# A change to a kernel

A Trainium2 kernel in raw Bass. Each change is traced through the code before it is run; then its result is given, and at the end why.

## The inputs

From the reference program:

~~~python
D_MODEL = 2048
BATCH = 1
SEQ = 256
DEPTH = 2
DEC_BATCH = 8
DEC_SEQ = 4
PAST_LEN = 2048
PAGE_SIZE = 128
N_MIXERS = 2
N_HG = (DEPTH + 1) // 2
N_GLA = DEPTH // 2
HG_KEY = 128
HG_HEADS = D_MODEL // HG_KEY
HG_VAL = D_MODEL // HG_HEADS
HG_DIM = HG_HEADS * HG_KEY
GLA_HEADS = 4
GLA_KEY_DIM = D_MODEL // 2
GLA_VAL_DIM = D_MODEL
GLA_KEY = GLA_KEY_DIM // GLA_HEADS
GLA_VAL = GLA_VAL_DIM // GLA_HEADS
GLA_RANK = 16
GLA_GATE_NORM = 16.0
GLA_IN = 2 * GLA_KEY_DIM + 2 * GLA_VAL_DIM + GLA_RANK
D_FF = 4 * D_MODEL
CHUNK = 64
ALPHA = (2.0 * DEPTH) ** 0.25
BETA = (8.0 * DEPTH) ** -0.25
EPS = 1e-5
kernel_name = "hgrn2_gla_adaln_deepnorm_step"
_drawn_inputs = setup_inputs
def setup_inputs(seed: int = 0) -> dict:
    key = jax.random.key(seed)
    ks = jax.random.split(key, 32)
    nrm = lambda k, shape, s: jax.random.normal(k, shape, jnp.float32) * s
    d_sc = D_MODEL ** -0.5
    hg_w_in = jnp.concatenate([
        nrm(ks[0], (N_HG, D_MODEL, HG_DIM), d_sc),
        nrm(ks[1], (N_HG, D_MODEL, HG_DIM), d_sc),
        nrm(ks[2], (N_HG, D_MODEL, HG_DIM), d_sc * BETA),
        nrm(ks[3], (N_HG, D_MODEL, HG_DIM), d_sc)], -1)
    gla_w_in = jnp.concatenate([
        nrm(ks[4], (N_GLA, D_MODEL, GLA_KEY_DIM), d_sc),
        nrm(ks[5], (N_GLA, D_MODEL, GLA_KEY_DIM), d_sc),
        nrm(ks[6], (N_GLA, D_MODEL, GLA_VAL_DIM), d_sc * BETA),
        nrm(ks[7], (N_GLA, D_MODEL, GLA_VAL_DIM), d_sc),
        nrm(ks[8], (N_GLA, D_MODEL, GLA_RANK), d_sc)], -1)
    return {
        "x_prompt": nrm(ks[9], (BATCH, SEQ, D_MODEL), 1.0),
        "x_sample": nrm(ks[10], (DEC_BATCH, DEC_SEQ, D_MODEL), 1.0),
        "state_hgrn": nrm(ks[11], (N_HG, DEC_BATCH, HG_HEADS, HG_KEY, HG_VAL), 0.5),
        "state_gla": nrm(ks[12], (N_GLA, DEC_BATCH, GLA_HEADS, GLA_KEY, GLA_VAL), 0.5),
        "c_prompt": nrm(ks[13], (BATCH, D_MODEL), 1.0),
        "c_sample": nrm(ks[14], (DEC_BATCH, D_MODEL), 1.0),
        "w_ada": nrm(ks[15], (DEPTH, D_MODEL, 6 * D_MODEL), d_sc * 0.5),
        "b_ada": nrm(ks[16], (DEPTH, 6 * D_MODEL), 0.02),
        "ln_w": 1.0 + nrm(ks[17], (DEPTH, 2, D_MODEL), 0.02),
        "ln_b": nrm(ks[18], (DEPTH, 2, D_MODEL), 0.02),
        "hg_w_in": hg_w_in,
        "hg_lb_raw": nrm(ks[19], (N_HG, HG_DIM), 0.5),
        "hg_norm_w": 1.0 + nrm(ks[20], (N_HG, HG_DIM), 0.02),
        "hg_w_out": nrm(ks[21], (N_HG, HG_DIM, D_MODEL), HG_DIM ** -0.5 * BETA),
        "gla_w_in": gla_w_in,
        "gla_w_gk2": nrm(ks[22], (N_GLA, GLA_RANK, GLA_KEY_DIM), GLA_RANK ** -0.5),
        "gla_b_gk": nrm(ks[23], (N_GLA, GLA_KEY_DIM), 0.1),
        "gla_norm_w": 1.0 + nrm(ks[24], (N_GLA, GLA_VAL_DIM), 0.02),
        "gla_w_out": nrm(ks[25], (N_GLA, GLA_VAL_DIM, D_MODEL), GLA_VAL_DIM ** -0.5 * BETA),
        "w_up": nrm(ks[26], (DEPTH, D_MODEL, D_FF), d_sc),
        "w_down": nrm(ks[27], (DEPTH, D_FF, D_MODEL), D_FF ** -0.5 * BETA),
    }
def setup_inputs(seed=0):
    import zlib
    import numpy as np
    out = dict(_drawn_inputs(seed))
    spreads = {}
    factors = {'hg_norm_w': 8.0, 'gla_norm_w': 8.0}
    for name, (base, spread) in spreads.items():
        noise = np.random.default_rng([zlib.crc32(name.encode()), seed]).standard_normal(out[name].shape)
        drawn = base * np.exp(spread * noise) if base else spread * noise
        out[name] = __import__('jax').numpy.asarray(drawn.astype(out[name].dtype))
    for name, factor in factors.items():
        out[name] = (out[name] * factor).astype(out[name].dtype)
    return out
~~~

## The kernel

This version passes the check below. Parts that the changes do not touch are left out, as marked.

~~~python
import numpy as np
import concourse.bass as bass
from concourse import mybir
F32 = mybir.dt.float32
F32R = mybir.dt.float32r
U8 = mybir.dt.uint8
ALU = mybir.AluOpType
ACT = mybir.ActivationFunctionType
P = 128
D = 2048
KB = D // P
TP, NB, TB = 256, 8, 4
TS = NB * TB
T = TP + TS
NSEQ = 1 + NB
DEPTH = 2
# ... lines 17 to 24 left out
RING = 8
# ... lines 26 to 28 left out
class Stage:
    def __init__(self, before, iters, steps, ada=None, emptied_by="", lead=0, opening=None, first=0):
        self.first = first
        self.before, self.iters, self.steps, self.lead = before, iters, steps, lead
# ... lines 33 to 57 left out
    def items(self, n):
        return self.opening if isinstance(n, int) and n == self.first else self.order
    def tile(self, n, g):
        return self.w0 + (n - self.first) * self.steps + g
# ... lines 62 to 66 left out
        return sum(count for t, count in self.ada.items() if t < s)
    def emptied(self, n, p):
        e = self.emptied_by[p]
        return e, self.emptied0[e] + (n - self.first) * self.emptied_by.count(e) + self.emptied_by[:p + 1].count(e)
    def bank(self, p):
        return 2 * ((self.p0 + p) % 2)
# ... lines 73 to 75 left out
        st, p = self, p - 2
# ... lines 77 to 86 left out
    def ring(self, n, kind, i):
        if isinstance(n, int) and n == self.first and (kind, i) in self.opening_place:
            r = self.r0 + self.opening_place[(kind, i)]
            return r % RING, r // RING + 1
        pos = self.place[(kind, i)] if (kind, i) in self.place else self.per + i - self.steps
        r = self.r0 + self.extra + pos
        if isinstance(n, int):
            r += (n - self.first) * self.per
            return r % RING, r // RING + 1
        return r % RING, r // RING + 1 + (n - self.first) * (self.per // RING)
    def evicted(self, n, at):
        st, at = self, at - RING
# ... lines 99 to 112 left out
def lead_tiles(chunk, first=0, last=KB):
# ... lines 114 to 122 left out
MLP_LEAD = (first_weights(0, 3) + lead_tiles(0, 0, 8) + first_weights(3, 4) + lead_tiles(0, 8, 12) + first_weights(4, 5) +
            lead_tiles(0, 12) + first_weights(5, 6))
MLP_OPENING = list(MLP_LEAD)
for step in range(3, 64):
    MLP_OPENING += [("a", i) for i in range(32) if step == max(12 * (i // 8), 8)] + first_weights(step + 3, min(step + 4, 64))
HG = Stage(None, HG_PAIRS, 16, {3: 3, 4: 3, 5: 3, 6: 3, 7: 4}, "AVAV", lead=4 * KB, opening=HG_OPENING)
HGO = Stage(HG, 1, 32, {0: 4, 1: 4, 2: 6, 3: 2, 11: 4, 13: 4, 15: 4, 17: 4}, emptied_by="V" * 8)
MLP0 = Stage(HGO, 4, 64, {s: 8 for s in range(0, 48, 12)}, "A" * 8 + "V" * 8, lead=KB, opening=MLP_OPENING)
# ... lines 131 to 135 left out
GLO = Stage(GLA, 1, 32, emptied_by="V" * 8)
MLP1 = Stage(GLO, 4, 64, emptied_by="A" * 8 + "V" * 8, lead=KB, opening=MLP_LEAD + first_weights(6, 64))
# ... lines 138 to 147 left out
class Memory:
# ... lines 149 to 163 left out
    def scratch(self, regions, items):
        out, spots = {}, [list(r) for r in regions]
        sized = [(int(np.prod(i[1][1:])) * (1 if U8 in i else 4), i) for i in items]
        for size, (name, shape, *dtype) in sorted(sized, key=lambda si: -si[0]):
            size = (size + 31) // 32 * 32
            spot = min((s for s in spots if s[0] + size <= s[1]), key=lambda s: s[1] - s[0], default=None)
            assert spot, (name, size, [b - a for a, b in spots])
            out[name.split(".")[1]] = self.put(name.replace(".", "_"), shape, dtype[0] if dtype else F32, at=spot[0])
            spot[0] += size
        return out
def build_program(nc, A):
    mem = Memory(nc)
    raw = mem.put("raw", [P, RING, 1024])
# ... lines 177 to 181 left out
    mod_at = mem.at
    mod = mem.put("mod", [P, DEPTH, 6 * KB, NSEQ])
    ident = mem.put("ident", [P, P])
    ones = mem.put("ones", [P, P])
# ... lines 186 to 189 left out
    lnv = mem.put("lnv", [P, 2, DEPTH, 2, KB])
# ... lines 191 to 200 left out
    mu = mem.put("mu", [P, T])
    rstd_at = mem.at
    rstd = mem.put("rstd", [P, T])
# ... lines 204 to 214 left out
    mlp_b = mem.scratch([(act1, end)], [("mlp.r", [P, 2, 2, T]), ("mlp.ada", [P, 512]), ("mlp.sq", [P, KB, T]), ("mlp.ds", [P, T])])
# ... lines 216 to 223 left out
    gl = mem.scratch([(mod_at, mod_at + 6 * KB * NSEQ * 4), (c1_at, rstd_at),
# ... lines 225 to 228 left out
        ("gl.ksm", [96, 2, 2, P], F32R), ("gl.s0", [P, 4, 2, GLA_V]), ("gl.s1", [P, 2, 2, GLA_V]), ("gl.gk2", [P, 2, P]), ("gl.sel", [P, NB // 2, 2, TB])])
    gl_qz = gl["suf"][:, :, :].rearrange("p j t -> p (j t)").rearrange("p (j b q c) -> p j b q c", j=2, b=2, c=36)
    gl_qw = gl["suf"][:, :, :].rearrange("p j t -> p (j t)").rearrange("p (j b c) -> p j b c", j=2, b=2)
    gl_os = gl["v"][:, :, :].rearrange("p v t -> p (v t)")[:, 0:GLA_V]
    gl_sk = mem.put("gl_sk", [P, 2, 3, TS], at=mem.start["gl_kt"])
# ... lines 234 to 239 stand in the diff
    def S(name):
        if name not in sems:
            sems[name] = nc.alloc_semaphore(name)
        return sems[name]
    raw_loaded = [S(f"raw_loaded{i}") for i in range(RING)]
    hi_ready = S("hi_ready")
    lo_ready = S("lo_ready")
    tile_done = S("tile_done")
    ada_used = S("ada_used")
    panel_read = {"A": S("panel_read_act"), "V": S("panel_read_dve")}
# ... lines 250 to 263 left out
    z_done = S("z_done")
    z_ready = S("z_ready")
    ln_sum, ln_mean, ln_centered = S("ln_sum"), S("ln_mean"), S("ln_centered")
    ln_parts, ln_parts_out = S("ln_parts"), S("ln_parts_out")
    half_done, ln_dsum, ln_delta, ln_spread = S("half_done"), S("ln_dsum"), S("ln_delta"), S("ln_spread")
# ... lines 269 to 276 stand in the diff
    def mixer(m, loads, stores, own):
# ... lines 278 to 315 left out
    def panel(st, p, n=2):
# ... lines 317 to 323 left out
    def in_register(engine, *values):
# ... lines 325 to 343 stand in the diff
        engine.wait_ge(M["ps_stored"], 16 * prompt)
    def mixer_stores(engine, i):
        if i == 0:
            mixer_stored(engine, H, HG_PAIRS, HG_PAIRS)
# ... lines 348 to 352 left out
    def _(sp):
        for dst, src in ((ident[:, :], A["const_ident"]), (boot["c"][0:1, :], A["c_prompt"]),
                         (boot["c"][1:NSEQ, :], A["c_sample"])):
            sp.dma_start(dst, src).then_inc(c_loaded, 16)
        for dst, src in ((boot["x"][:, 0, :], A["x_prompt"][0, 0:P, :]), (boot["x"][:, 1, :], A["x_prompt"][0, P:TP, :]),
                         (boot["x"][0:TS, 2, :], A["x_sample"].rearrange("b t d -> (b t) d"))):
            sp.dma_start(dst, src).then_inc(x_loaded, 16)
        def load(st, n, source):
            for at, (kind, i) in enumerate(st.items(n)):
                slot, _ = st.ring(n, kind, i)
                before = st.evicted(n, at)
                if before:
                    in_register(sp, before[1] + 1)
                    if not isinstance(n, int):
                        sp.wait_ge(c_loaded, 16)
                    sp.wait_ge(lo_ready if before[0] == "w" else ada_used, before[1] + 1)
# ... lines 369 to 374 left out
        def run(st, source, written_out=1):
# ... lines 376 to 419 left out
        run(MLP0, mlp_tile(0))
        run(GL0, gl0_tile)
        run(GLA, gla_tile)
        run(GLO, out_tile(gla_out, GLO_ORDER))
# ... lines 424 to 433 stand in the diff
        mm, turn = nc.tensor.matmul, nc.tensor.transpose
        def gemm(st, n, g, p, t, x_hi, x_lo, blocks=(0, 1), between=None, banks=None, apart=False):
            if t == 0 and not banks:
                free = st.bank_free(n, p)
                if free:
                    pe.wait_ge(panel_read[free[0]], free[1])
            pe.wait_ge(lo_ready, st.tile(n, g) + 1)
# ... lines 441 to 453 left out
        def ada(st, n, i, kb, bank, col, first, kind="a"):
            slot, count = st.ring(n, kind, i)
            pe.wait_ge(raw_loaded[slot], 16 * count)
# ... lines 457 to 460 left out
        def ada_turn(count, places, src):
            pe.wait_ge(ada_copied, count)
# ... lines 463 to 469 left out
        def sample_scores(at, lhs, rhs, start=True, stop=True):
            for j in range(2):
                mm(b6[32 * j:32 * j + 32, at:at + 32], lhs, rhs, start=start, stop=stop, skip_group_check=True,
                   tile_position=(0, 32 * j))
# ... lines 474 to 547 left out
        def near_scores(bank, at, lhs, rhs, c, L, start=True, stop=True):
            step = 1 if L <= 5 else 2
            for j in range(0, 4, step):
                k = c + 32 * j
                last = mm(bank[32 * j:32 * j + 32, at:at + 32], lhs[:, k:k + 32],
                          rhs[:, k:k + 32] if L <= 5 else rhs[:, k + 32:k + 64], start=start, stop=stop,
                          skip_group_check=True, tile_position=(0, 32 * j))
# ... lines 555 to 618 left out
        def hg_out_head(pn, h):
# ... lines 620 to 629 left out
            mm(b7[:, 0:TP], tm[:, h, 0, :], att[:, h, 0:2, :].rearrange("p a t -> p (a t)"), start=True, stop=False,
               skip_group_check=True)
            mm(b7[:, P:TP], tm[:, h, 1, :], att[:, h, 2, :], start=False, stop=False, skip_group_check=True)
            mm(b7[:, TP:T], hg["ts"][:, h, :].bitcast(F32), hg["atts"][:, h, :], start=False, stop=False,
               skip_group_check=True)
            mm(b7[:, TP:T], hg["os"][:, :], hg["sel"][:, h].rearrange("p q b t -> p (q b t)"), start=False, stop=True,
               skip_group_check=True).then_inc(H["o_done"], 1)
# ... lines 637 to 764 left out
        def out_projection(st, tail, event):
            for s, (p, t) in enumerate(GLO_ORDER):
# ... lines 767 to 772 left out
                gemm(st, 0, s, p, t, a_hi, a_lo, banks=(b6, b7) if p == 2 else None, between=(lambda: provisional_mean(2)) if s == 26 else lambda: [
                    tail(x) for x in ((2 * s + 1,) if s < 5 else (11, 12) if s == 5 else ())], apart=s == 31)
        def provisional_mean(i):
            pe.wait_ge(ln_sum, i + 1)
            mm(b4[:, 0:T], ones[:, :], mu[:, :], start=True, stop=True).then_inc(ln_mean, 1)
        def layer_norm(i, filler=None):
            for c in range(4):
                pe.wait_ge(ln_squared, 6 * i + (c + 1 if c < 3 else 5))
                for j in range(4 if c < 3 else 3):
                    last = mm(b5[32 * j:32 * j + 32, 0:T], ones[:, 0:32], mlp_b["sq"][:, 4 * c + j, :], start=c == 0,
                              stop=c == (3 if j < 3 else 2), skip_group_check=True, tile_position=(0, 32 * j))
            last.then_inc(ln_parts, 1)
            pe.wait_ge(ln_dsum, i + 1)
            mm(b7[:, 0:T], ones[:, :], mlp_b["ds"][:, :], start=True, stop=True).then_inc(ln_delta, 1)
            pe.wait_ge(ln_squared, 6 * i + 6)
            mm(b4[:, 0:T], ones[:, :], mlp_b["sq"][:, KB - 1, :], start=True, stop=False)
            pe.wait_ge(ln_parts_out, i + 1)
# ... lines 790 to 798 stand in the diff
        def lead_ada(st, first, last):
            if first == 0:
                pe.wait_ge(mod_ready, ADA_HGO2 if st is MLP0 else ADA_LOW)
            for i in range(first, last):
                ada(st, 0, i, i, b6, 0, i == 0, kind="lead")
        def ln1_ada(first, last):
            if first == 0:
                pe.wait_ge(mod_ready, ADA_MLP0 + MLP0.iters - 1)
            for i in range(first, last):
                ada(GL0, 0, i, i, b6, 0, i == 0)
        def mlp(st, event, with_ada):
            for n in range(st.iters):
                for s in range(64):
# ... lines 812 to 827 left out
                    if n == 0 and s == 5:
                        count = ADA_LN0 if with_ada else ADA_LN2
# ... lines 830 to 927 left out
        def gl_read_out(n, q):
# ... lines 929 to 933 left out
            for b in range(2):
                for j in range(2):
                    g = 32 * (2 * b + j)
                    last = mm(b7[g:g + 32, :], gl_qw[:, j, b, 32 * q:32 * q + 32],
                              gl["s0"][:, (2 * q + b) % 4, j, :], start=q == 0, stop=q == 3, skip_group_check=True,
                              tile_position=(0, g))
# ... lines 940 to 951 left out
        def gl_sample_out(n):
# ... lines 953 to 959 left out
            for v in range(4):
                last = mm(b6[:, 32 * v:32 * v + 32], gl_os[:, v * P:(v + 1) * P],
                          gl["sel"][:, :, :, :].rearrange("p q b t -> p (q b t)"), start=False, stop=v == 3,
                          skip_group_check=True)
            last.then_inc(G["oi_done"], 1)
        def gl_out_block(n, v):
# ... lines 966 to 974 left out
            mm(bank[:, P:TP], gl["vt"][:, 1, v * P:(v + 1) * P], gl["att"][:, 2, :], start=False, stop=True,
               skip_group_check=True).then_inc(G["o_done"], 1)
# ... lines 977 to 1040 left out
        for n in range(1, GLA_HEADS):
            gl_iteration(n, True)
# ... lines 1043 to 1063 stand in the diff
        step = tally.step
        F = nc.scalar.activation
        def cast(st, n, g):
            slot, count = st.ring(n, "w", g)
            act.wait_ge(raw_loaded[slot], 16 * count)
            if not isinstance(n, int) or st.tile(n, g) >= SPLIT:
                act.wait_ge(tile_done, st.tile(n, g) - (SPLIT - 1))
            F(w_hi[:, st.split_slot(g)].rearrange("p k n -> p (k n)"), raw[:, slot, :], ACT.Copy).then_inc(hi_ready, 1)
        def panel_done(st, n, g):
            act.wait_ge(tile_done, st.tile(n, g) + 1)
        def h_chunk(c):
            if c >= 2:
                act.wait_ge(a_ready, c - 1)
            for i in range(4):
                kb = 4 * c + i
                last = F(ln["h"][:, c % 2, i, 0:TP], z[:, kb, 0:TP], ACT.Identity, scale=c1[:, kb, 0:1],
                         bias=c0[:, kb, 0:1])
# ... lines 1081 to 1083 left out
            F(a_hi[:, 4 * c:4 * c + 4, :], ln["h"][:, c % 2], ACT.Copy).then_inc(a_high, 1)
        def h_piece(i, e, n):
# ... lines 1086 to 1088 left out
            act.wait_ge(ln_scaled, 5 * i + n + 1)
# ... lines 1090 to 1188 left out
        def hg_ada_copy(used, count, bank=b5):
# ... lines 1190 to 1283 left out
        def hg_iteration(n, last_n=False):
# ... lines 1285 to 1294 left out
        def hg_opening():
# ... lines 1296 to 1308 left out
            F(hg["v"][:, 1, :], b5[:, 0:T], ACT.Copy).then_inc(panel_read["A"], 1)
# ... lines 1310 to 1323 left out
            hg_iteration(n)
        tally.end(HG_PAIRS - 2)
# ... lines 1326 to 1331 stand in the diff
                if s == 5:
# ... lines 1333 to 1335 left out
        def hgo_ada_copy(bank, used, count):
            act.wait_ge(ada_used, HGO.ada_tile(0, used))
            act.wait_ge(ada_turned, count - 1)
            F(hg["ada"][:, 0:256], bank[:, 0:256], ACT.Copy).then_inc(ada_copied, 1)
        def hg_out_projection():
# ... lines 1341 to 1363 left out
            split_o(3)
# ... lines 1365 to 1370 stand in the diff
                if s == 18:
                    hgo_ada_copy(b6, 2 * KB, ADA_HGO2)
                early_squares(0, s)
# ... lines 1374 to 1379 stand in the diff
                square(i, 0, 0, 4)
# ... lines 1381 to 1388 stand in the diff
            act.wait_ge(ada_turned, count - 1)
            F(to, b6[:, 0:256], ACT.Copy).then_inc(ada_copied, 1)
        def layer_norm(i, e, casts=None):
            square(i, 4, 14, 15)
            square(i, 5, 15, 16)
            act.wait_ge(ln_parts, i + 1)
# ... lines 1395 to 1400 stand in the diff
            h_piece(i, e, 0)
            h_piece(i, e, 1)
            cast(casts, 0, 3)
            if casts is GL0:
                cast(GL0, 0, 4)
                h_piece(i, e, 2)
                cast(GL0, 0, 5)
                h_piece(i, e, 3)
                cast(GL0, 0, 6)
                cast(GL0, 0, 7)
                h_piece(i, e, 4)
                cast(GL0, 0, 8)
                return
            h_piece(i, e, 2)
            cast(casts, 0, 4)
            h_piece(i, e, 3)
            cast(casts, 0, 5)
            cast(casts, 0, 6)
            h_piece(i, e, 4)
# ... lines 1420 to 1427 stand in the diff
                    p = s // 4 - 1
                    panel_done(st, n, s - 1)
                    r = mlp_b["r"][:, p % 2]
                    if p >= 2:
                        act.wait_ge(act_ready, act_base[e] + 8 * n + p - 1)
                    F(r, panel(st, p), ACT.Relu).then_inc(panel_read["A"], 1)
                    act.wait_ge(panel_read["A"], st.emptied(n, p)[1])
                    F(act_hi[:, 2 * p:2 * p + 2, :], r, ACT.Square).then_inc(act_high, 1)
                if with_ada and s == 49:
                    act.wait_ge(ada_used, st.ada_tile(n, st.n_ada))
                    act.wait_ge(ada_turned, ADA_MLP0 - 1 + n)
                    F(mlp_b["ada"][:, :], b4[:, :], ACT.Copy).then_inc(ada_copied, 1)
# ... lines 1440 to 1544 left out
        def gl_iteration(n, prev, last_n=False):
# ... lines 1546 to 1558 left out
        def gl_opening():
            for g in range(6, len(GL_FIRST)):
# ... lines 1561 to 1565 left out
                elif g == 10:
                    panel_done(GL0, 0, 9)
                    F(gl["low"][:, :], b5[:, 0:T], ACT.Copy).then_inc(G["low_read"], 1)
                elif g == 11:
                    panel_done(GL0, 0, 10)
                    act.wait_ge(z_ready, 2)
                    F(gl["q"][:, :, :], panel(GLA, 0), ACT.Copy, scale=GLA_K ** -0.5).then_inc(panel_read["A"], 1)
# ... lines 1573 to 1590 left out
        gl_iteration(GLA_HEADS - 1, True, last_n=True)
        out_projection(GLO, lambda s: gl_step(GLA_HEADS, s, False, True))
# ... lines 1593 to 1620 stand in the diff
        step = tally.step
        V = nc.vector
        def split(st, n, g):
            slot, _ = st.ring(n, "w", g)
            dve.wait_ge(hi_ready, st.tile(n, g) + 1)
            s = st.split_slot(g)
            V.tensor_tensor(w_lo[:, s].rearrange("p k n -> p (k n)"), raw[:, slot, :],
                            w_hi[:, s].rearrange("p k n -> p (k n)").bitcast(F32), ALU.subtract).then_inc(lo_ready, 1)
# ... lines 1629 to 1632 left out
        def sample_h(first, last):
# ... lines 1634 to 1636 left out
            V.tensor_tensor(h, h, per_token(c0[:, k, 1:NSEQ]), ALU.add).then_inc(a_sample, 1)
        def mod_update(layer, block0, groups, count, src):
            dve.wait_ge(ada_turned, count)
            for i in range(groups):
                out = mod[:, layer, cols(block0 + 8 * i, 8), :].rearrange("p (j s) q -> p s j q", s=2)
                bias = b_ada[:, layer, cols(block0 + 8 * i, 8)].rearrange("p (j s) -> p s j", s=2)
# ... lines 1643 to 1648 left out
        V.tensor_copy(boot["c_f"].rearrange("p k q -> p (k q)"), main[:, 0, 0:KB * NSEQ]).then_inc(boot_read, 1)
# ... lines 1650 to 1685 left out
        def quarter_update(q):
# ... lines 1687 to 1690 left out
            bias = b_ada[:, 0, 0:2 * KB].rearrange("p (m k) -> p m k", m=2)[:, :, k].rearrange(
# ... lines 1692 to 1742 left out
            V.tensor_tensor(x, x, src, ALU.mult).then_inc(panel_read["V"], 1)
# ... lines 1744 to 1896 left out
        def hg_iteration(n, last_n=False):
# ... lines 1898 to 1933 left out
                    last = V.tensor_copy(hg["sel"][:, h, :, b, :], ident[:, g:g + 4 * TB].rearrange("p (q t) -> p q t", t=TB))
# ... lines 1935 to 1944 left out
        def residual(st, n, p, layer, gate, j, banks=None):
# ... lines 1946 to 1960 left out
            last.then_inc(panel_read["V"], 1)
            dve.wait_ge(panel_read["V"], st.emptied(n, p)[1])
            zk = z[:, 2 * j:2 * j + 2, TP:T]
            V.tensor_tensor(zk, zk, zs[:, :, :], ALU.add).then_inc(z_done, 1)
            dve.wait_ge(z_done, z_before[st] + 8 * n + j + 1)
        def residual_block(st, n, p, layer, gate, i, norm):
# ... lines 1967 to 1972 left out
            if i:
                last.then_inc(panel_read["V"], 1)
                dve.wait_ge(panel_read["V"], st.emptied(n, p)[1])
            else:
                step(last)
            V.tensor_tensor(z[:, kb, TP:T], z[:, kb, TP:T], zs[:, i, :], ALU.add).then_inc(ln_centered, 1)
            dve.wait_ge(ln_centered, 6 * norm + 5 + i)
            last = V.tensor_tensor(mlp_b["ds"][:, :], mlp_b["ds"][:, :], z[:, kb, :], ALU.add)
            if i:
# ... lines 1982 to 1987 stand in the diff
            dve.wait_ge(tile_done, st.tile(n, st.steps - 1) + 1)
            residual_block(st, n, p, layer, gate, 1, norm)
        def early_norm(i, e, s):
# ... lines 1991 to 1994 left out
            if s == 26 and e is not None:
                layer, which = divmod(i, 2)
                w, b = lnv[:, 0, layer, which, :], lnv[:, 1, layer, which, :]
                nl, shift = (i + 1) // 2, 3 * ((i + 1) % 2)
# ... lines 1999 to 2013 left out
            elif s == 31:
                center(3, 12, 16)
# ... lines 2016 to 2028 stand in the diff
                    for x in range(11, 18):
# ... lines 2030 to 2032 left out
                if s and s - 1 in GLO_DONE:
                    p = GLO_DONE.index(s - 1)
                    dve.wait_ge(tile_done, st.tile(0, s - 1) + 1)
                    if p == 0:
# ... lines 2037 to 2043 stand in the diff
            pn = HG_PAIRS - 1
# ... lines 2045 to 2061 left out
            low_part(1, 3, o_buf[:, 12:16, :])
            split(HGO, 0, 8)
# ... lines 2064 to 2070 stand in the diff
                    mod_update(1, 0, 1, ADA_HGO2, [b7[:, 0:256]])
                if s and s - 1 in OUT_DONE:
                    p = OUT_DONE.index(s - 1)
                    dve.wait_ge(tile_done, HGO.tile(0, s - 1) + 1)
# ... lines 2075 to 2081 stand in the diff
        def layer_norm(i, e, splits=None):
            def shift(first, last):
                step(V.tensor_tensor(z[:, first:last, :], z[:, first:last, :],
                                     mu[:, :].unsqueeze(1).to_broadcast([P, last - first, T]), ALU.subtract))
            def scale(first, last):
                V.tensor_tensor(z[:, first:last, :], z[:, first:last, :],
                                rstd[:, :].unsqueeze(1).to_broadcast([P, last - first, T]), ALU.mult).then_inc(ln_scaled, 1)
            dve.wait_ge(ln_delta, i + 1)
            step(V.tensor_scalar(mu[:, :], b7[:, 0:T], 1.0 / D, None, ALU.mult))
            ds = mlp_b["ds"][:, :]
            step(V.tensor_tensor(ds, mu[:, :], mu[:, :], ALU.mult))
# ... lines 2093 to 2106 stand in the diff
                if n >= 3:
                    dve.wait_ge(a_ready, A_BASE[e] + n - 1)
                dve.wait_ge(ln_scaled, 5 * i + n + 1)
# ... lines 2110 to 2141 left out
            shift(12, 16)
            low(3)
            piece(4)
# ... lines 2145 to 2157 stand in the diff
                    p = s // 4 - 1
                    r = mlp_b["r"][:, p % 2]
                    dve.wait_ge(act_high, act_base[e] + 8 * n + p + 1)
                    step(V.tensor_tensor(r, r, r, ALU.mult))
                    V.tensor_tensor(act_lo[:, 2 * p:2 * p + 2, :], r, act_hi[:, 2 * p:2 * p + 2, :].bitcast(F32),
                                    ALU.subtract).then_inc(act_ready, 1)
                if s % 4 == 0 and s > 32:
                    if s == 36:
                        dve.wait_ge(z_ready, 1 if st is MLP0 else 3)
                    dve.wait_ge(tile_done, st.tile(n, s - 1) + 1)
# ... lines 2168 to 2177 stand in the diff
        def mlp_stage(st, e, layer, with_ada, name):
            mlp(st, e, 0, layer, with_ada)
            tally.start(name)
            with dve.Fori(1, st.iters - 1) as n:
# ... lines 2182 to 2302 left out
        def gl_iteration(n, prev, last_n=False):
# ... lines 2304 to 2318 left out
                last = V.tensor_tensor(gl["sel"][:, :, b, :], one, two, ALU.add)
# ... lines 2320 to 2345 left out
        gl_iteration(GLA_HEADS - 1, True, last_n=True)
        out_projection(GLO, lambda s: gl_step(GLA_HEADS, s, False, True), 4, 1)
# ... lines 2348 to 2361 stand in the diff
        nc.gpsimd.memset(eps[:, :], EPS).then_inc(boot_set, 1)
        def sums(M, buf, n, steps_before):
            for L in range(1, 9):
# ... lines 2365 to 2367 left out
                nc.gpsimd.tensor_tensor(suf1, suf1, last_of(pre2), ALU.add).then_inc(pool_step, 1)
                pool.wait_ge(pool_step, steps_before + 8 * n + L)
                nc.gpsimd.tensor_tensor(pre2, pre2, last_of(pre1), ALU.add).then_inc(M["sums_ready"], 1)
        pool_steps = 0
        def step(instruction):
            nonlocal pool_steps
            pool_steps += 1
            instruction.then_inc(pool_step, 1)
            pool.wait_ge(pool_step, pool_steps)
        def feature_sum(i, before):
            for j in range(EARLY // 2):
                pool.wait_ge(z_done, before + j + 1)
                for kb in (2 * j, 2 * j + 1):
# ... lines 2381 to 2383 left out
                    add = nc.gpsimd.tensor_tensor(mu[:, :], first, z[:, kb, :], ALU.add)
                    if kb < EARLY - 1:
                        step(add)
            add.then_inc(ln_sum, 1)
# ... lines 2388 to 2405 left out
        pool_steps += 8 * GLA_HEADS
# ... lines 2407 to 2417 stand in the diff
    def step(self, instruction):
        self.count += 1
        instruction.then_inc(self.sem, 1)
        self.engine.wait_ge(self.sem, self.count + self.turn)
    def start(self, name):
        self.name, self.before = name, self.count
    def at(self, n, first):
        self.turn = n * STEPS[self.name] - first * STEPS[self.name]
    def end(self, iterations):
        assert self.count - self.before == STEPS[self.name], (self.name, self.count - self.before)
        self.count, self.turn = self.before + iterations * STEPS[self.name], 0
# ... lines 2429 to 2457 left out
~~~

## The check

Each version is built for the chip and then run in the instruction-level simulator with its race detector on. The run must end, and the outputs must be finite and agree with the reference within bounds. A version can fail by a data race, a semaphore race, a deadlock, NaN or inf, wrong values, a read of memory that it has not written, or a refusal by the build. The simulator fills memory that was never written with NaN and refuses most reads of bytes that still belong to an earlier tile.

## Change 1, to the kernel above

~~~diff
--- before.py
+++ after.py
@@ -234,6 +234,9 @@
     gl_sv = mem.put("gl_sv", [P, 4, 3, TS], at=mem.start["gl_ksm"])
     hg_s3 = hg["sq"][:, :].rearrange("p (a c t) -> p a c t", a=4, c=3)
     yout = mem.scratch([(act0, act1)], [("yout.y", [P, 3, D])])["y"]
+    fin = mem.scratch([(mod_at, mod_at + 6 * KB * NSEQ * 4)], [
+        ("fin.wb", [P, 512]), ("fin.col", [P, 3]), ("fin.sel", [P, 4])])
+    fin |= {name: mlp_b["sq"][:, i, :] for i, name in enumerate("vex")}
     main = nc.alloc_psum_tensor("main", [P, 4, 512], F32)
     b4, b5, b6, b7 = (nc.alloc_psum_tensor(f"bank{i}", [P, 512], F32) for i in (4, 5, 6, 7))
     sems = {}
@@ -269,8 +272,8 @@
     ln_squared, ln_var, ln_rstd, ln_scaled = S("ln_squared"), S("ln_var"), S("ln_rstd"), S("ln_scaled")
     y_turned, y_stored = S("y_turned"), S("y_stored")
     y_read = {"A": S("y_read_act"), "V": S("y_read_dve")}
-    y_last = S("y_last")
-    y_ready = S("y_ready")
+    z_scaled = S("z_scaled")
+    y_exp, y_set, y_cols, y_wb = S("y_exp"), S("y_set"), S("y_cols"), S("y_wb")
     h_terms = S("h_terms")
     z_before = {HGO: 0, MLP0: 7, GLO: 6 + 8 * MLP0.iters, MLP1: 13 + 8 * MLP0.iters}
     act_base = {2: 0, 5: 8 * MLP0.iters}
@@ -325,19 +328,26 @@
         for value in values:
             if not isinstance(value, int):
                 engine.compute_val(value)
-    def y_bank(g):
-        return main[:, g % 8] if g % 8 < 4 else (b4, b5, b6, b7)[g % 8 - 4]
+    y_free, y_last = MLP1.bank(14), MLP1.bank(15)
+    y_bank = [main[:, y_free], main[:, y_free + 1], b6, main[:, y_last], b7, b4, main[:, y_last + 1], b5, main[:, y_free]]
+    fin_at = next(g for g in range(56, 60) if MLP1.ring(MLP1.iters - 1, "w", g)[0] + 1 == MLP1.ring(MLP1.iters - 1, "w", g + 1)[0])
+    fin_slot = MLP1.ring(MLP1.iters - 1, "w", fin_at)[0]
+    fin_rows = raw[0:2, fin_slot:fin_slot + 2, :].rearrange("p s n -> p (s n)")
     def y_copied(g):
-        for engine, copies in Y_COPIES.items():
-            if g in copies:
-                return engine, copies.index(g) + 1
+        engine = "VA"[g % 2]
+        return engine, g // 2 + 1
     def y_piece(g):
-        c, i = divmod(g, 3)
-        return yout[0:P if i < 2 else TS, i, c * 512:(c + 1) * 512]
-    ys = A["y_prompt"][0, 0:P, :], A["y_prompt"][0, P:TP, :], A["y_sample"].rearrange("b t d -> (b t) d")
-    def y_out(g):
-        c, i = divmod(g, 3)
-        return ys[i][:, c * 512:(c + 1) * 512]
+        if g == 8:
+            return yout[:, 2, 0:512]
+        i, c = divmod(g, 4)
+        return yout[:, i, c * 512:(c + 1) * 512]
+    def y_factor(g):
+        return fin["col"][:, g // 4:g // 4 + 1]
+    def y_sample_store(engine, first, last):
+        engine.wait_ge(y_read["V"], 5)
+        for c in range(first, last):
+            engine.dma_start(A["y_sample"].rearrange("b t d -> (b t) d")[:, c * 512:(c + 1) * 512],
+                             yout[32 * c:32 * c + TS, 2, 0:512]).then_inc(y_stored, 16)
     def mixer_stored(engine, M, per_slot, prompt):
         for stored in M["s_stored"]:
             engine.wait_ge(stored, 16 * per_slot)
@@ -424,10 +434,12 @@
         run(MLP1, mlp_tile(1))
         mixer_stored(sp, H, HG_PAIRS, HG_PAIRS)
         mixer_stored(sp, G, GLA_HEADS * NB // 2, GLA_HEADS * 2)
-        for g in Y_STORES:
+        for g in range(8):
             engine, count = y_copied(g)
             sp.wait_ge(y_read[engine], count)
-            sp.dma_start(y_out(g), y_piece(g)).then_inc(y_stored, 16)
+            i, c = divmod(g, 4)
+            sp.dma_start(A["y_prompt"][0, i * P:(i + 1) * P, c * 512:(c + 1) * 512], y_piece(g)).then_inc(y_stored, 16)
+        y_sample_store(sp, 2, 4)
         sp.wait_ge(y_stored, 16 * 12)
     @block.tensor
     def _(pe):
@@ -790,9 +802,6 @@
             mm(b4[:, 0:T], ones[:, :], rstd[:, :], start=False, stop=True).then_inc(ln_var, 1)
             if filler:
                 filler(0, RING)
-            else:
-                for _ in range(16):
-                    mm(b6[:, 0:P], ones[:, :], ones[:, :], start=True, stop=True)
         def first_chunk(e):
             pe.wait_ge(a_ready, A_BASE[e] + 1)
             return lambda: pe.wait_ge(a_ready, a_at(e, 0))
@@ -1043,21 +1052,50 @@
         out_projection(GLO, lambda s: gl_step(GLA_HEADS, s, False, True), 4)
         layer_norm(2, lambda first, last: lead_ada(MLP1, first, last))
         mlp(MLP1, 5, False)
+        def y_turn(g):
+            i, c = divmod(g, 4)
+            for j in range(4):
+                mm(y_bank[g][:, j * P:(j + 1) * P], z[:, 4 * c + j, i * P:(i + 1) * P], ident[:, :], start=j == 0, stop=False,
+                   is_transpose=True, skip_group_check=True)
+        def y_sample_turn():
+            for j in range(4):
+                for c in range(4):
+                    mm(y_bank[8][32 * c:32 * c + TS, j * P:(j + 1) * P], z[:, 4 * c + j, TP:T], ident[:, :], start=j == 0, stop=False,
+                       skip_group_check=True, tile_position=(0, 32 * c))
+        def y_shift(i):
+            for c in range(4):
+                mm(y_bank[4 * i + c][:, :], fin["x"][32 * c:32 * c + 2, i * P:(i + 1) * P], fin["wb"][32 * c:32 * c + 2, :],
+                   start=False, stop=True, skip_group_check=True, tile_position=(32 * c, 0)).then_inc(y_turned, 1)
+        def y_sample_shift():
+            for c in range(4):
+                last = mm(y_bank[8][32 * c:32 * c + TS, :], fin["x"][0:2, TP:T], fin_rows[:, c * 512:(c + 1) * 512],
+                          start=False, stop=True, skip_group_check=True, tile_position=(0, 32 * c))
+            last.then_inc(y_turned, 1)
         layer_norm(3)
+        pe.wait_ge(panel_read["V"], MLP1.emptied(MLP1.iters - 1, 15)[1])
+        pe.wait_ge(z_scaled, 4)
+        for g in range(4):
+            y_turn(g)
+        pe.wait_ge(ln_spread, 4)
+        y_turn(4)
+        y_turn(5)
+        pe.wait_ge(ln_rstd, 4)
+        for i in range(2):
+            turn(b5[:, i * P:(i + 1) * P], rstd[:, i * P:(i + 1) * P], ident[:, :])
         for c in range(4):
-            if c < 3:
-                pe.wait_ge(y_ready, c + 1)
-            else:
-                pe.wait_ge(y_last, 1)
-            for i in range(3):
-                g = 3 * c + i
-                r = P if i < 2 else TS
-                if g >= 8:
-                    engine, count = y_copied(g - 8)
-                    pe.wait_ge(y_read[engine], count)
-                for j in range(4):
-                    last = turn(y_bank(g)[0:r, j * P:(j + 1) * P], z[:, 4 * c + j, i * P:i * P + r], ident[:, :])
-                last.then_inc(y_turned, 1)
+            last = mm(b5[32 * c:32 * c + TS, TP:TP + 1], rstd[:, TP:T], ident[:, 0:1], start=True, stop=True,
+                      skip_group_check=True, tile_position=(0, 32 * c))
+        last.then_inc(y_cols, 1)
+        pe.wait_ge(y_wb, 16 * 4)
+        pe.wait_ge(y_set, 1)
+        y_shift(0)
+        y_turn(6)
+        pe.wait_ge(y_set, 2)
+        y_turn(7)
+        y_shift(1)
+        pe.wait_ge(y_read["V"], 1)
+        y_sample_turn()
+        y_sample_shift()
     @block.scalar
     def _(act):
         tally = Tally(act, act_step)
@@ -1326,6 +1364,7 @@
         hg_iteration(HG_PAIRS - 1, last_n=True)
         def out_projection(st, tail):
             for s in range(32):
+                third_square(2, s)
                 cast(st, 0, s + AHEAD)
                 for x in ((2 * s, 2 * s + 1) if s < 5 else (10, 11, 12, 13) if s == 5 else ()):
                     tail(x)
@@ -1365,6 +1404,7 @@
             hgo_ada_copy(b5, KB, ADA_HGO)
             cast(HGO, 0, 8)
             for s in range(6, 32):
+                third_square(0, s)
                 cast(HGO, 0, s + AHEAD)
                 if s in (9, 11):
                     hg_store(pn, (s - 9) // 2)
@@ -1374,6 +1414,9 @@
         def square(i, n, first, last):
             act.wait_ge(ln_centered, 6 * i + n + 1)
             F(mlp_b["sq"][:, first:last, :], z[:, first:last, :], ACT.Square).then_inc(ln_squared, 1)
+        def third_square(i, s):
+            if s == 31:
+                square(i, 2, 8, 12)
         def early_squares(i, s):
             if s == 28:
                 mixer_stores(act, i)
@@ -1381,8 +1424,12 @@
             elif s == 30:
                 square(i, 1, 4, 8)
             elif s == 31:
-                square(i, 2, 8, 12)
                 square(i, 3, 12, 14)
+                if i == 3:
+                    act.wait_ge(ln_squared, 6 * i + 2)
+                    for kb in range(4, 8):
+                        last = F(z[:, kb, :], z[:, kb, :], ACT.Identity, scale=lnv[:, 0, 1, 1, kb:kb + 1])
+                    last.then_inc(z_scaled, 1)
         hg_out_projection()
         def filler_copy(used, count, to):
             act.wait_ge(ada_used, used)
@@ -1395,6 +1442,8 @@
             F(rstd[:, :], b5[:, 0:T], ACT.Copy, scale=1.0 / 32).then_inc(ln_parts_out, 1)
             act.wait_ge(ln_spread, i + 1)
             step(F(rstd[:, :], rstd[:, :], ACT.Ln, bias=eps[:, :]))
+            if e is None:
+                F(fin["e"], rstd[:, :], ACT.Exp, scale=fin["sel"][:, 3:4]).then_inc(y_exp, 1)
             F(rstd[:, :], rstd[:, :], ACT.Exp, scale=-0.5).then_inc(ln_rstd, 1)
             if e is None:
                 return
@@ -1420,8 +1469,17 @@
         def mlp(st, e, n, with_ada, last_n=False):
             opening = isinstance(n, int) and n == 0
             for s in range(4 if opening else 0, 64):
+                if last_n:
+                    third_square(1 if st is MLP0 else 3, s - 32)
                 if not (last_n and st is MLP1 and s + AHEAD >= 64):
                     cast(st, n, s + AHEAD)
+                if last_n and st is MLP1 and s == 8:
+                    for r, v in enumerate((A["ln_w"], A["ln_b"])):
+                        act.dma_start(fin["wb"][r:P:32, :], v[1, 1].rearrange("(c f) -> c f", f=512)).then_inc(y_wb, 16)
+                if last_n and st is MLP1 and s == fin_at:
+                    act.wait_ge(lo_ready, MLP1.tile(n, fin_at + 1) + 1)
+                    for r, v in enumerate((A["ln_w"], A["ln_b"])):
+                        act.dma_start(fin_rows[r:r + 1, :], v[1, 1:2, :]).then_inc(y_wb, 16)
                 if opening and s == 4:
                     filler_copy(st.a0 + KB, ADA_LN0 if with_ada else ADA_LN2, mlp_b["ada"][:, 0:256])
                 if s % 4 == 0 and (8 if opening else 4) <= s <= 32 or opening and s == 7:
@@ -1593,28 +1651,11 @@
         layer_norm(2, 5, MLP1)
         mlp_stage(MLP1, 5, False)
         layer_norm(3, None)
-        def y_affine(c):
-            act.wait_ge(ln_scaled, 5 * 3 + c + 1)
-            for kb in range(4 * c, 4 * c + 4):
-                last = F(z[:, kb, :], z[:, kb, :], ACT.Identity, scale=lnv[:, 0, 1, 1, kb:kb + 1],
-                         bias=lnv[:, 1, 1, 1, kb:kb + 1])
-            last.then_inc(y_ready, 1)
-        def y_copy(first, last):
-            for g in Y_COPIES["A"][first:last]:
-                act.wait_ge(y_turned, g + 1)
-                F(y_piece(g), y_bank(g)[0:P if g % 3 < 2 else TS, :], ACT.Copy).then_inc(y_read["A"], 1)
-        y_affine(0)
-        y_copy(0, 1)
-        y_affine(1)
-        y_copy(1, 3)
-        y_affine(2)
-        y_copy(3, 7)
-        for g in (5, 8):
-            act.wait_ge(y_read["A"], y_copied(g)[1])
-            act.dma_start(y_out(g), y_piece(g)).then_inc(y_stored, 16)
-        y_copy(7, 8)
-        act.wait_ge(y_read["A"], 8)
-        act.dma_start(y_out(11), y_piece(11)).then_inc(y_stored, 16)
+        act.wait_ge(y_set, 2)
+        for g in range(1, 9, 2):
+            act.wait_ge(y_turned, g + 1)
+            F(y_piece(g), y_bank[g][:, :], ACT.Identity, scale=y_factor(g)).then_inc(y_read["A"], 1)
+        y_sample_store(act, 0, 2)
     @block.vector
     def _(dve):
         tally = Tally(dve, dve_step)
@@ -1982,6 +2023,11 @@
                 last.then_inc(ln_dsum, 1)
             else:
                 step(last)
+        def scale_z(first, last):
+            dve.wait_ge(ln_squared, 6 * 3 + (4 if last < KB else 6))
+            V.tensor_tensor(z[:, first:last, :], z[:, first:last, :],
+                            lnv[:, 0, 1, 1, first:last].unsqueeze(2).to_broadcast([P, last - first, T]), ALU.mult
+                            ).then_inc(z_scaled, 1)
         def last_panel(st, n, p, layer, gate, norm):
             dve.wait_ge(half_done, norm + 1)
             residual_block(st, n, p, layer, gate, 0, norm)
@@ -2016,13 +2062,15 @@
                 dve.wait_ge(ln_squared, 6 * i + 1)
                 dve.wait_ge(ln_centered, 6 * i + 4)
                 step(V.tensor_tensor(mlp_b["ds"][:, :], z[:, 12, :], z[:, 13, :], ALU.add))
+                if i == 3:
+                    scale_z(8, 14)
         def out_projection(st, tail, e, layer):
             for s in range(32):
                 if s == 1:
                     low_part(e, 2, o_buf[:, 8:12, :])
                 for x in ((2 * s, 2 * s + 1) if s < 5 else (10,) if s == 5 else ()):
                     tail(x)
-                if s == 31:
+                if s >= 29:
                     early_norm(2, 5, s)
                 split(st, 0, s + AHEAD)
                 if s == 5:
@@ -2037,7 +2085,7 @@
                         if layer:
                             dve.wait_ge(z_ready, 2)
                     residual(st, 0, p, layer, 2, p, (b6, b7) if p == 2 else None)
-                if s < 31:
+                if s < 29:
                     early_norm(2, 5, s)
             last_panel(st, 0, 7, layer, 2, 2)
         def hg_out_projection():
@@ -2064,7 +2112,7 @@
             hg_masked(pn)
             mod_update(0, 88, 1, ADA_HGO, [b7[:, 0:256]])
             for s in range(6, 32):
-                if s == 31:
+                if s >= 29:
                     early_norm(0, 2, s)
                 split(HGO, 0, s + AHEAD)
                 if s == 22:
@@ -2075,7 +2123,7 @@
                     residual(HGO, 0, p, 0, 2, p)
                 if 7 <= s <= 10:
                     hg_state(pn, s - 7, (b4, b5, b7, b4)[s - 7])
-                if s < 31:
+                if s < 29:
                     early_norm(0, 2, s)
             last_panel(HGO, 0, 7, 0, 2, 0)
         hg_out_projection()
@@ -2093,14 +2141,15 @@
             dve.wait_ge(ln_var, i + 1)
             V.scalar_tensor_tensor(out=rstd[:, :], in0=b4[:, 0:T], scalar=1.0 / D, in1=ds, op0=ALU.mult, op1=ALU.subtract
                                    ).then_inc(ln_spread, 1)
+            if e is None:
+                step(V.tensor_scalar(fin["v"], mu[:, :], fin["sel"][:, 2:3], fin["sel"][:, 1:2], ALU.mult, ALU.add))
+                dve.wait_ge(y_exp, 1)
+                V.tensor_tensor(fin["x"], fin["v"], fin["e"], ALU.mult).then_inc(y_set, 1)
+                dve.wait_ge(y_cols, 1)
+                V.tensor_copy(fin["col"][:, :], b5[:, 0:TP + 1:P]).then_inc(y_set, 1)
+                return
             shift(0, 4)
             dve.wait_ge(ln_rstd, i + 1)
-            if e is None:
-                for c in range(4):
-                    if c:
-                        shift(4 * c, 4 * c + 4)
-                    scale(4 * c, 4 * c + 4)
-                return
             def piece(n):
                 first, last = PIECES[n]
                 scale(first, last)
@@ -2145,13 +2194,22 @@
             split(splits, 0, 5)
             split(splits, 0, 6)
             low(4)
+        def fin_select():
+            sel = fin["sel"]
+            step(V.tensor_tensor(sel[:, 0:2], ident[:, 0:2], ident[:, 32:34], ALU.add))
+            step(V.tensor_tensor(sel[:, 0:2], sel[:, 0:2], ident[:, 64:66], ALU.add))
+            step(V.tensor_tensor(sel[:, 0:2], sel[:, 0:2], ident[:, 96:98], ALU.add))
+            V.tensor_scalar(sel[:, 2:3], sel[:, 0:1], -1.0, None, ALU.mult)
+            step(V.tensor_scalar(sel[:, 3:4], sel[:, 1:2], 0.5, None, ALU.mult))
         def mlp(st, e, n, layer, with_ada, last_n=False):
             opening = isinstance(n, int) and n == 0
             for s in range(4 if opening else 0, 64):
-                if last_n and s == 63:
+                if last_n and s >= 61:
                     early_norm(*((1, 3) if st is MLP0 else (3, None)), s - 32)
                 if not (last_n and st is MLP1 and s + AHEAD >= 64):
                     split(st, n, s + AHEAD)
+                if last_n and st is MLP1 and s == 8:
+                    fin_select()
                 if opening and s == 6:
                     mod_update(1, *((8, 1, ADA_LN0) if with_ada else (88, 1, ADA_LN2)), [b7])
                 if s % 4 == 0 and (8 if opening else 4) <= s <= 32 or opening and s == 7:
@@ -2168,10 +2226,13 @@
                     residual(st, n, s // 4 - 1, layer, 5, s // 4 - 9)
                 if with_ada and s == 54:
                     mod_update(1, 16 * n + 16, 2, ADA_MLP0 + n, [b6[:, 0:256], b6[:, 256:512]])
-                if last_n and 32 <= s < 63:
+                if last_n and 32 <= s < 61:
                     early_norm(*((1, 3) if st is MLP0 else (3, None)), s - 32)
             if last_n:
                 last_panel(st, n, 15, layer, 5, 1 if st is MLP0 else 3)
+                if st is MLP1:
+                    dve.wait_ge(ln_dsum, 4)
+                    scale_z(14, 16)
             else:
                 dve.wait_ge(tile_done, st.tile(n, 63) + 1)
                 residual(st, n, 15, layer, 5, 7)
@@ -2348,14 +2409,10 @@
         layer_norm(2, 5, MLP1)
         mlp_stage(MLP1, 5, 1, False, "mlp1_dve")
         layer_norm(3, None)
-        dve.wait_ge(ln_scaled, 5 * 3 + 4)
-        for kb in range(12, 16):
-            last = V.tensor_scalar(z[:, kb, :], z[:, kb, :], lnv[:, 0, 1, 1, kb:kb + 1], lnv[:, 1, 1, 1, kb:kb + 1],
-                                   ALU.mult, ALU.add)
-        last.then_inc(y_last, 1)
-        for g in Y_COPIES["V"]:
+        dve.wait_ge(y_set, 2)
+        for g in range(0, 9, 2):
             dve.wait_ge(y_turned, g + 1)
-            V.tensor_copy(y_piece(g), y_bank(g)[0:P if g % 3 < 2 else TS, :]).then_inc(y_read["V"], 1)
+            V.tensor_scalar(y_piece(g), y_bank[g][:, :], y_factor(g), None, ALU.mult).then_inc(y_read["V"], 1)
     @block.gpsimd
     def _(pool):
         nc.gpsimd.memset(ones[:, :], 1.0)
@@ -2407,11 +2464,12 @@
         feature_sum(2, z_before[GLO])
         affine(2)
         feature_sum(3, z_before[MLP1] + 8 * (MLP1.iters - 1))
+        pool.wait_ge(ln_squared, 6 * 3 + 1)
+        nc.gpsimd.tensor_tensor(z[:, 0:4, :], z[:, 0:4, :], lnv[:, 0, 1, 1, 0:4].unsqueeze(2).to_broadcast([P, 4, T]),
+                                ALU.mult).then_inc(z_scaled, 1)
     block.__exit__(None, None, None)
 STEPS = {"hg_act": 9, "hg_dve": 7, "gl_act": 7, "gl_dve": 5, "mlp0_dve": 8, "mlp1_dve": 8}
 BOOT_LOADS = 8
-Y_COPIES = {"A": [0, 1, 2, 3, 4, 5, 8, 11], "V": [6, 7, 9, 10]}
-Y_STORES = [0, 1, 2, 3, 4, 6, 7, 9, 10]
 class Tally:
     def __init__(self, engine, sem):
         self.engine, self.sem, self.count, self.turn = engine, sem, 0, 0
~~~

### Trace

1. Hunks in order.
 - Setup adds `fin` (`wb`, `col`, `sel`) over mod layer 0 and `v`,`e`,`x` over `sq` blocks 0 to 2. It adds semaphores `z_scaled, y_exp, y_set, y_cols, y_wb` and drops `y_last, y_ready`.
 - `y_bank`, `fin_rows`, `y_copied`, `y_piece` and the stores are rewritten.
 - PE loses the 16 filler matmuls and gains `y_turn`, `y_shift` and the sample forms.
 - ACT moves square 2 to the top of step 31, scales z 4..7, makes `e`, issues four DMAs, and copies odd g.
 - DVE moves `early_norm` for steps 29 and 30 ahead of the split, and adds `scale_z`, `fin_select`, `fin` v/x/col and the even copies.
 - Pool scales z 0..3.

2. Does the algebra hold? `sel` 0 is 1 on partitions 0,32,64,96, and `sel` 1 is 1 on 1,33,65,97. `sel` 2 is -sel0 and `sel` 3 is 0.5*sel1. Then v = mu*sel2 + sel1, which is -mu on row 0 and 1 on row 1. e = exp(sel3*ln(var+eps)), which is 1 on row 0 and the deviation on row 1. So x holds (-mu, std), and `wb` rows r=0,1 hold w and b. The bank sums w*z - mu*w + std*b, and the factor rstd gives the old result.

3. Space: 6*16*9*4 = 3456 bytes. The items take 2048, 32 and 32, so they fit. Layer 0 of `mod` and the gl buffers sharing those bytes are written over by `fin` only from step 8 of MLP1's last trip on. By then ACT and DVE have waited for MLP1 tiles on PE, which lie after GLO, and `mixer_stores` at step 28 covers the state stores. Only the body of its second branch is left out.

4. `sq` blocks 0..2 reused: PE's reads end with `ln_parts`. ACT writes `e` after `ln_parts` and `ln_spread`; DVE writes `v` after `ln_var`, which PE raises later. `e` reads rstd after a stepped Ln. DVE waits `y_exp` before x.

5. Who may still read z when it is scaled? Norm 3 counts `ln_squared` from 18.
 - Pool waits 19, square 0 done.
 - ACT waits 20 before z 4..7.
 - DVE `scale_z(8, 14)` waits 22, squares 2 and 3, after the stepped ds sum of z 12 and 13.
 - `scale_z(14, 16)` waits `ln_dsum` 4 and 24.
 
 The increments come from ACT in order 0..5, because `third_square` precedes `early_squares`. Each scaler adds one to `z_scaled`, four in all, and PE waits 4. Pool's feature sum has finished before any centering. The ranges are disjoint.

6. Could those waits cycle? DVE at s=63 centers 12..15 and then waits 22. ACT's square 3 needs `ln_centered` 22, which that center raises first. Then DVE's last panel raises 5 and 6, ACT does squares 4 and 5 in `layer_norm`, and DVE's wait for 24 is met. No casts or splits remain there.

7. The moved early norms in the other stages: DVE waits for `ln_mean` at step 27, ahead of the moved ones. In the out-projections PE raises it around s=26, needing only tiles split at earlier steps. ACT's square 2 before its cast at 31 needs a DVE center; `early_norm` at 31 itself precedes its split, and DVE's earlier splits need only casts ACT has issued. The exact step of center 2 is left out, but either 30 or 31 closes. In the MLPs no residual falls on 61..63, so nothing swaps there.

8. `fin_select` steps: it adds tally steps only with `last_n`, outside the counted Fori over n = 1..2, so `STEPS` stays at 8. Its `sel` 2 write carries no increment, but the next stepped instruction on the same engine follows it, and the reader comes a panel loop later.

9. `fin_rows`: slots fin_slot and +1 hold tiles fin_at and fin_at+1, with fin_at in 56..59. The next user of either slot would be tile 64 or later, which the last trip has none of. ACT waits `lo_ready` for fin_at+1, which DVE meets at step fin_at+1-AHEAD. That also covers both casts through `hi_ready`. Two [1, 2048] rows match two slots of 1024. `y_wb` reaches 64 from four DMAs, and PE waits the full 64. The `wb` destination steps 32 partitions in dim 0 with four rows, a DMA pattern rather than an engine operand.

10. Banks for the transposes.
 - g0 and g1 are panel 14's, g3 and g6 panel 15's; PE waits for the read count of panel 15.
 - b6 was last read by ACT's filler copy, long before.
 - b7 and b4 are written after `ln_spread` 4, which follows DVE's reads of b7 and b4.
 - b5 is overwritten by the rstd turns after `ln_parts_out` and `ln_rstd`, and by g7 after `y_set` 2, raised by the column copy.
 - g8 reuses g0's bank after `y_read["V"]` 1.
 
 ACT and DVE read distinct banks from each other and from PE's current writes.

11. Accumulation bits: `y_turn` starts at j=0, clearing the bank, and j=1..3 overwrite clear bits and set them. The Trainium skill's PSUM page says an fp32 transpose does set its bits, the exception being 1- and 2-byte outputs. So `y_shift` with `start=False` adds. In the sample form each column tile starts only on its own quadrant, at j=0, so later c do not clear earlier ones. For b5, the four `start=True` columns clear bits but not the turned data, as that page states.

12. Row tiles: `y_shift` uses K=2 at partitions 0,32,64,96, with operands starting there and `tile_position` (32c, 0). That page warns against different row tiles in one bank; the four go to four banks (main free, free+1, b6, main last; then b7, b4, last+1, b5). The sample shift keeps row tile 0 in four quadrants.

13. Columns: `b5[:, 0:TP + 1:P]` is 0,128,256, three columns into `col` [P, 3]. rstd is equal across partitions, so column 0 of a turn is the per-token value. Column 256 holds sample tokens at 32c+t, matching bank 8's rows.

14. Counts: `y_turned` runs 1..4, 5..8, 9, matching g+1. V copies 5, A copies 4. Stores are 8+2 on SP and 2 on ACT, twelve in all, as the last wait says. The sample stores read `yout[32c.., 2, 0:512]` after V reaches 5, which is g=8.

15. Weighing: no fault was found. The riskiest access is the accumulate onto transposed data in `y_shift`, closed by the fp32 transpose setting its bits after `start=j == 0`. Next is the overwrite of `raw`, closed by `act.wait_ge(lo_ready, MLP1.tile(n, fin_at + 1) + 1)`. The residue of doubt is the builder's view of a transpose group continued by a plain matmul, and the left-out early norm lines. The forecast is a pass.

Verdict before the run: it passes the check (chance of passing: 82 in 100).

### Result

The version passed the check. It also gave the right result on a Trainium2 chip.

## Why change 1 passed

A near version failed with a semaphore race:

~~~text
SemaphoreRace: DVE (I-36503) increments semaphore 159:z_scaled from 3 to 4 and is not ordered after PE (I-28526)'s wait for it >= 3, which can be met by Pool (I-36849) (incremented it to 1) and also by this update: on hardware the wait may pass after either.
~~~

From that version to this one (the hunks that bear on the fault; 16 others are left out):

~~~diff
--- before.py
+++ after.py
@@ -784,5 +788,5 @@
             pe.wait_ge(ln_sum, i + 1)
             mm(b4[:, 0:T], ones[:, :], mu[:, :], start=True, stop=True).then_inc(ln_mean, 1)
-        def layer_norm(i, filler=None, early=None):
+        def layer_norm(i, filler=None):
             for c in range(4):
                 pe.wait_ge(ln_squared, 6 * i + (c + 1 if c < 3 else 5))
@@ -795,6 +799,4 @@
             pe.wait_ge(ln_squared, 6 * i + 6)
             mm(b4[:, 0:T], ones[:, :], mlp_b["sq"][:, KB - 1, :], start=True, stop=False)
-            if early:
-                early()
             pe.wait_ge(ln_parts_out, i + 1)
             mm(b4[:, 0:T], ones[:, :], rstd[:, :], start=False, stop=True).then_inc(ln_var, 1)
@@ -1052,32 +1054,30 @@
         mlp(MLP1, 5, False)
         def y_turn(g):
-            i, c = divmod(g - (g > 4), 4)
+            i, c = divmod(g, 4)
             for j in range(4):
-                turn(y_bank[g][:, j * P:(j + 1) * P], z[:, 4 * c + j, i * P:(i + 1) * P], ident[:, :])
+                mm(y_bank[g][:, j * P:(j + 1) * P], z[:, 4 * c + j, i * P:(i + 1) * P], ident[:, :], start=j == 0, stop=False,
+                   is_transpose=True, skip_group_check=True)
         def y_sample_turn():
             for j in range(4):
                 for c in range(4):
-                    mm(y_bank[4][32 * c:32 * c + TS, j * P:(j + 1) * P], z[:, 4 * c + j, TP:T], ident[:, :], start=True, stop=False,
+                    mm(y_bank[8][32 * c:32 * c + TS, j * P:(j + 1) * P], z[:, 4 * c + j, TP:T], ident[:, :], start=j == 0, stop=False,
                        skip_group_check=True, tile_position=(0, 32 * c))
         def y_shift(i):
             for c in range(4):
-                mm(y_bank[5 * i + c][:, :], fin["x"][32 * c:32 * c + 2, i * P:(i + 1) * P], fin["wb"][32 * c:32 * c + 2, :],
+                mm(y_bank[4 * i + c][:, :], fin["x"][32 * c:32 * c + 2, i * P:(i + 1) * P], fin["wb"][32 * c:32 * c + 2, :],
                    start=False, stop=True, skip_group_check=True, tile_position=(32 * c, 0)).then_inc(y_turned, 1)
         def y_sample_shift():
             for c in range(4):
-                last = mm(y_bank[4][32 * c:32 * c + TS, :], fin["x"][32 * c:32 * c + 2, TP:T], fin["wb"][32 * c:32 * c + 2, :],
-                          start=False, stop=True, skip_group_check=True, tile_position=(32 * c, 32 * c))
+                last = mm(y_bank[8][32 * c:32 * c + TS, :], fin["x"][0:2, TP:T], fin_rows[:, c * 512:(c + 1) * 512],
+                          start=False, stop=True, skip_group_check=True, tile_position=(0, 32 * c))
             last.then_inc(y_turned, 1)
-        def y_first():
-            pe.wait_ge(panel_read["V"], MLP1.emptied(MLP1.iters - 1, 14)[1])
-            pe.wait_ge(z_scaled, 3)
-            y_turn(0)
-        layer_norm(3, early=y_first)
-        y_turn(1)
-        y_turn(2)
+        layer_norm(3)
         pe.wait_ge(panel_read["V"], MLP1.emptied(MLP1.iters - 1, 15)[1])
         pe.wait_ge(z_scaled, 4)
-        y_turn(3)
-        y_sample_turn()
+        for g in range(4):
+            y_turn(g)
+        pe.wait_ge(ln_spread, 4)
+        y_turn(4)
+        y_turn(5)
         pe.wait_ge(ln_rstd, 4)
         for i in range(2):
~~~

The easiest place to break is the scaling of `z` before the output transposes. Four parts increment `z_scaled`: Pool for `z[:, 0:4, :]`, ACT for blocks 4 to 7, and DVE in `scale_z(8, 14)` and `scale_z(14, 16)`. Nothing orders Pool's increment and DVE's last one between themselves, so a count of 3 does not show that Pool's part is done. PE's `pe.wait_ge(z_scaled, 4)` equals the total of the four increments and can pass only when all have landed. It stands before every `y_turn`.

The near version waited in `y_first` with `pe.wait_ge(z_scaled, 3)` and then ran `y_turn(0)`, which reads the blocks Pool scales. The message names DVE's increment from 3 to 4 as not ordered after PE's wait for 3, which Pool's increment can also meet. ACT and the two DVE increments could therefore make 3 without Pool, and `y_bank[0]` could receive unscaled `z`. That version also waited for 4, but only after this early turn. The change drops `y_first` and the `early` hook.

The rule that decides this comes from the message: the increments that meet a wait must not be interchangeable with one that is ordered neither after the wait nor after the increments that the wait counts.

A second risk is held by `start=j == 0`. By the PSUM page, one start clears the bank's bits and later blocks set theirs, so `y_shift` with `start=False` adds.

The trace in hindsight. The forecast was right. Step 5 decided it: three engines scale disjoint ranges, "four in all, and PE waits 4", which is the wait that the near version placed only after its first turns. It did not spell out that a lower count would be ambiguous.

Step 1 is false in "issues four DMAs": ACT issues six, two for `wb`, two for `fin_rows` and two sample stores; step 14 counts those two correctly.

Step 7 is false in "so nothing swaps there": in the MLPs no residual is involved, but at steps 61 and 62 `early_norm` now runs before the step's `split`, which MLP0 still issues there. The swap did no harm.

Step 7 also rested on left-out lines for center 2 and for where PE raises `ln_mean` in the first projection. Step 10's "long before" for `b6` also rests partly on unprinted lines.

The pass settles step 15's doubt about a transpose group continued by a plain matmul, in the simulator and, by the reported chip run, in values there.

To carry over. When several unordered engines increment one semaphore for different parts of a buffer, check that each wait demands the full total, or that every increment it does not count is ordered after the wait or after the increments that it counts; otherwise a wait for fewer, placed early to start on one part, does not say which part is ready.
